# A change to a kernel

A Trainium2 kernel in raw Bass. Each change is traced through the code before it is run; then its result is given, and at the end why.

## The inputs

From the reference program:

~~~python
D_MODEL = 1024
BATCH = 1
SEQ = 512
DEPTH = 1
HEAD_DIM = 64
ATTN_GROUPS = ((128, 1), (512, 4), (2048, 16))
N_GROUPS = len(ATTN_GROUPS)
ATTN_HEADS_PER_GROUP = 4
ATTN_GROUP_WIDTH = ATTN_HEADS_PER_GROUP * HEAD_DIM
Q_BLOCK = 128
ROPE_THETA = 10000.0
RWKV_HEADS = 8
RWKV_WIDTH = RWKV_HEADS * HEAD_DIM
DECAY_LORA = 32
ICLR_LORA = 32
GATE_LORA = 96
RWKV_GN_EPS = 64e-5
D_FF = 4 * D_MODEL
PLE_DIM = 256
NORM_EPS = 1e-6
ATTN_QKV_COLS = 3 * N_GROUPS * ATTN_GROUP_WIDTH
RWKV_SPLITS = (RWKV_WIDTH, 2 * RWKV_WIDTH, 3 * RWKV_WIDTH,
               3 * RWKV_WIDTH + DECAY_LORA, 3 * RWKV_WIDTH + DECAY_LORA + ICLR_LORA)
RWKV_COLS = 3 * RWKV_WIDTH + DECAY_LORA + ICLR_LORA + GATE_LORA
GATE_COLS = 2 * D_MODEL
IN_COLS = ATTN_QKV_COLS + RWKV_COLS + GATE_COLS
N_HEADS = 8
HEAD_DIM_2 = D_MODEL // (2 * N_HEADS)
V_DIM = 2 * HEAD_DIM_2
ATT_QK_WIDTH = N_HEADS * 2 * HEAD_DIM_2
ATT_V_WIDTH = N_HEADS * V_DIM
ROPE_DIM = HEAD_DIM_2 // 4
ROPE_THETA_2 = 500000.0
def setup_inputs(seed=0):
    out = dict(first_inputs(seed))
    for name, value in second_inputs(seed + 1).items():
        if name != "x":
            out[name + "_2"] = value
    return out
def setup_inputs(seed=0):
    import zlib
    import numpy as np
    out = dict(_drawn_inputs(seed))
    spreads = {}
    factors = {'rwkv_k_k': 6.808,
     'rwkv_k_a': 3.651,
     'rwkv_ln_w': 4.302,
     'rwkv_ln_b': 4.075,
     'mix_post_norm': 4.126,
     'ffn_pre_norm': 4.496,
     'ffn_post_norm': 4.948,
     'ple_post_norm': 5.343,
     'norm_attn_g_2': 7.651,
     'lam_q1_2': 8.0,
     'lam_k1_2': 8.0,
     'lam_q2_2': 7.937,
     'lam_k2_2': 5.943,
     'subln_g_2': 8.0,
     'norm_mlp_g_2': 4.869,
     'final_norm_g_2': 2.877}
    for name, (base, spread) in spreads.items():
        noise = np.random.default_rng([zlib.crc32(name.encode()), seed]).standard_normal(out[name].shape)
        drawn = base * np.exp(spread * noise) if base else spread * noise
        out[name] = __import__('jax').numpy.asarray(drawn.astype(out[name].dtype))
    for name, factor in factors.items():
        out[name] = (out[name] * factor).astype(out[name].dtype)
    return out
~~~

## The kernel

This version passes the check below. Parts that the changes do not touch are left out, as marked.

~~~python
from contextlib import ExitStack, contextmanager
import numpy as np
import concourse.bass as bass
from concourse import mybir
F32 = mybir.dt.float32
F32R = mybir.dt.float32r
I32 = mybir.dt.int32
ALU = mybir.AluOpType
ACT = mybir.ActivationFunctionType
P = 128
T = 512
D = 1024
KT = D // P
NT = T // P
# ... lines 15 to 20 left out
N_RWKV = 14
U_QKV = 0
U_LORA = U_QKV + N_QKV
U_RKV = U_LORA + 2
U_GATE = U_LORA + N_RWKV
U_UP = U_GATE + 2 * KT
# ... lines 27 to 30 left out
U_STEP = U_HEADS + 3
U_GATE2 = U_STEP + 32
N_EARLY = 6
U_OUT2 = U_GATE2 + 2 * KT - N_EARLY
# ... lines 35 to 40 stand in the diff
O_OUT = O_GATE + 2 * KT
O_FFN = O_OUT + KT
O_PLE = O_FFN + 48
O_HEADS = O_PLE + KT
# ... lines 45 to 50 stand in the diff
    if n == 7:
        kind = ("gate", 2 + qt)
    elif qt < 3:
        kind = ("head", 3 * (n + 1) + qt)
    elif n < 4:
        kind = ("pool", n)
# ... lines 57 to 64 stand in the diff
    return min((FILL_AHEAD + sum(FILL.values()) * hp + before) // KT, 2 * KT)
POST_NORMS = (1, 3, 4, 7)
INPUTS = (0, 2, None, 5, 6)
# ... lines 68 to 77 left out
MATS = ("ident", "ones", "head_ones", "head_mean")
SCAN_MASKS = ("pair_lower", "pair_upper", "before", "upto", "lvl1", "lvl2", "lvl3", "lvl4", "lvl5")
LAM_INIT = 0.8 - 0.6 * float(np.exp(-0.0))
def shape_constants():
# ... lines 82 to 92 left out
    row, col = i[:, None], i[None, :]
# ... lines 94 to 102 left out
    scan_masks = np.concatenate([m[n] for n in SCAN_MASKS], 1)
# ... lines 104 to 118 left out
    small = np.zeros((P, 68))
# ... lines 120 to 133 left out
    def do(self, instruction, name="chain"):
# ... lines 135 to 148 left out
        before = dict(self.count)
# ... lines 150 to 156 left out
def build(nc, a):
    ctx = ExitStack()
    with ctx:
        sems = {}
        def S(name):
            if name not in sems:
                sems[name] = ctx.enter_context(nc.semaphore(name))
            return sems[name]
        def sbuf(stack, name, shape, dt=F32):
            return stack.enter_context(nc.sbuf_tensor(name, shape, dt))
        h = sbuf(ctx, "h", [P, KT, T])
        raw = [sbuf(ctx, f"raw{i}", [P, KT, P]) for i in range(RING)]
        WH = [sbuf(ctx, f"w_high{i}", [P, KT, P], F32R) for i in range(RING)]
        WL = [sbuf(ctx, f"w_low{i}", [P, KT, P], F32R) for i in range(RING)]
        UH = sbuf(ctx, "u_high", [P, KT, T], F32R)
        UL = sbuf(ctx, "u_low", [P, KT, T], F32R)
        par = sbuf(ctx, "params", [P, N_PARAMS])
        mats = sbuf(ctx, "mats", [P, len(MATS) * P])
        small = sbuf(ctx, "small", [P, 68])
        rstd = sbuf(ctx, "rstd", [P, T])
        acc = sbuf(ctx, "acc", [P, T])
        roots = sbuf(ctx, "roots", [P, 2 * NT])
        sq = sbuf(ctx, "sq", [P, T])
        tmp = [sbuf(ctx, f"tmp{i}", [P, T]) for i in range(2)]
        PS = ctx.enter_context(nc.psum_tensor("PS", [P, 8, 512], F32))
        M = {n: mats[:, i * P:(i + 1) * P] for i, n in enumerate(MATS)}
        def col(name, j=0):
            return par[:, PARAM_COLS[name] + j:PARAM_COLS[name] + j + 1]
        def over(m, n=NT):
            return m.unsqueeze(1).to_broadcast([P, n, P])
        def blk(x):
            return x.rearrange("p (a b) -> p a b", b=P)
# ... lines 189 to 207 left out
        smask = sbuf(rw, "scan_masks", [P, len(SCAN_MASKS) * P])
        K_ = {n: smask[:, i * P:(i + 1) * P] for i, n in enumerate(SCAN_MASKS)}
        lora_w = sbuf(rw, "lora_w", [P, 512])
        lora_g = sbuf(rw, "lora_g", [P, 512])
# ... lines 212 to 251 left out
        aT = sbuf(b2, "attn_out2", [P, KT, T])
# ... lines 253 to 260 left out
        lamw = sbuf(b2w, "lam_work", [P, 8])
# ... lines 262 to 266 left out
        st2 = sbuf(b2w, "stats2", [P, 2, 8])
        pz, pa, pb = (sbuf(b2w, n, [P, 16 + T]) for n in ("pool_in", "pool_sum_a", "pool_sum_b"))
        b2p = ExitStack()
        DH = sbuf(b2p, "pool_high", [P, 4, T], F32R)
# ... lines 271 to 281 left out
        z_dram = nc.dram_tensor("z_spill", (N_RWKV, P, T), F32, kind="Internal").ap()
        gate_dram = nc.dram_tensor("gate_spill", (2 * KT, P, T), F32, kind="Internal").ap()
        def half_columns(x, l, half):
            return x.rearrange("p (q h b) -> p q h b", h=2, b=2 ** l)[:, :, half, :]
# ... lines 286 to 288 left out
            return S(f"out_evicted{o % 2}"), o // 2 + 1
        block = ctx.enter_context(nc.Block())
# ... lines 291 to 297 stand in the diff
                    sp.wait_ge(S("split_done"), g * RING + (s + 1 - RING))
                    sp.dma_start(raw[s][:], groups[g, s]).then_inc(S(f"raw_in{s}"), 16)
            for u in range((N_UNITS // RING) * RING, N_UNITS):
                sp.wait_ge(S("split_done"), u + 1 - RING)
                sp.dma_start(raw[u % RING][:], a["w"][u]).then_inc(S(f"raw_in{u % RING}"), 16)
            sp.wait_ge(S("stored"), 16 * KT)
        @block.gpsimd
        def _(pool):
            lane = Lane(pool, S, "pool")
            def split(s, arrived, free):
# ... lines 308 to 311 left out
                lane.do(nc.gpsimd.tensor_scalar(flat(WH[s][:]), flat(raw[s][:]), 1.0, 0.0, ALU.mult, ALU.add),
# ... lines 313 to 341 left out
        def _(pe):
            def mm(out, lhsT, rhs, start=True, stop=True):
                return nc.tensor.matmul(out, lhsT, rhs, start=start, stop=stop)
            def product(out, s, slices, high, low, wait_slice=None, start=True, stop=True, after_slice=None):
# ... lines 346 to 356 left out
            def unit(u, o, high, low, wait_slice=None, after_slice=None):
                pe.wait_ge(S("split_done"), u + 1)
                if u == U_STEP + POOLW_STEP + 1:
                    pe.wait_ge(S("pool_copied"), KT)
                if o >= 2:
                    pe.wait_ge(*evicted(o - 2))
                product(PS[:, o % 2, :], u % RING, ALL, high, low, wait_slice, after_slice=after_slice)\
                    .then_inc(S("units_done"), 1)
            class Filler:
                def __init__(self, u, o, n):
                    self.u, self.o, self.left, self.k = u, o, n * KT, 0
                def slices(self, n):
                    for _ in range(min(n, self.left)):
                        if self.k == 0:
                            pe.wait_ge(S("split_done"), self.u + 1)
                            pe.wait_ge(*evicted(self.o - 2))
                        x = product(PS[:, self.o % 2, :], self.u % RING, [(self.k, self.k)], UH, UL,
                                    start=self.k == 0, stop=self.k == KT - 1)
                        self.k, self.left = self.k + 1, self.left - 1
                        if self.k == KT:
                            x.then_inc(S("units_done"), 1)
                            self.k, self.u, self.o = 0, self.u + 1, self.o + 1
# ... lines 379 to 389 left out
            def keep_clock(n):
                for _ in range(n):
                    mm(PS[:, 2, 0:P], M["ones"], M["ones"])
            def spread(n):
                pe.wait_ge(S("diag_ready"), n + 1)
                mm(PS[:, 3, :], M["ones"], acc[:]).then_inc(S("rms_spread"), 1)
            def post_norm(n):
                keep_clock(10)
                pe.wait_ge(S("squares_summed"), KT * (POST_NORMS.index(n) + 1))
                sum_tokens(acc[:], True, True).then_inc(S("norm_summed"), 1)
# ... lines 400 to 403 left out
            def first_units(u, o, n, squares):
# ... lines 405 to 409 left out
                unit(u, o, UH, UL, lambda k: pe.wait_ge(S("u_low"), KT * INPUTS.index(n) + k + 1), add_squares)
                add_squares(KT - 1)
                unit(u + 1, o + 1, UH, UL, None, lambda k: spread(n) if k == 3 else None)
            def input_split(n):
                return lambda k: pe.wait_ge(S("u_low"), KT * n + k + 1)
            def after_qkv(o):
                pe.wait_ge(*evicted(o))
                if o < 12:
                    if o >= 2:
                        pe.wait_ge(S("roped"), o - 1)
                    mm(PS[:, 2 + o % 2, :], rot1[:], tmp[o % 2][:]).then_inc(S("rotated"), 1)
                else:
                    i = o - 12
                    if i >= 2:
                        pe.wait_ge(S("v_token"), i - 1)
                    for t in range(NT):
# ... lines 426 to 432 stand in the diff
                elif o > 1:
                    unit(U_QKV + o, O_QKV + o, UH, UL)
# ... lines 435 to 437 left out
            def scores(i):
                r, n = i // 4, i % 4
                half, row = n // 2, 64 * (n % 2)
# ... lines 441 to 446 left out
                for g in range(3):
                    q = aq[row:row + 64, 2 * g + half, r::4]
# ... lines 449 to 452 left out
            def turn_probs(i):
# ... lines 454 to 456 left out
                for j in range(6):
                    x = nc.tensor.transpose(PS[:, 4 + j // 4, (j % 4) * P:(j % 4 + 1) * P],
                                            sp1[i % 2][:, j * P:(j + 1) * P], M["ident"])
                x.then_inc(S("probs_turned"), 1)
            def values(i):
# ... lines 462 to 467 left out
                for j in range(6):
                    g, t = (0, j) if j < 4 else (j - 3, r)
# ... lines 470 to 485 stand in the diff
                pe.wait_ge(S("k_squared"), hp + 1)
                mm(PS[:, 2, :], M["head_ones"], sq[:]).then_inc(S("k_summed"), 1)
            def bonus_and_gate(hp):
# ... lines 489 to 505 stand in the diff
                    if n == 2:
                        pe.wait_ge(S("lora_used"), 3 * hp + 2)
# ... lines 508 to 511 left out
                    for t in range(NT):
                        x = nc.tensor.transpose(PS[:, bank, t * P:(t + 1) * P], src[:, t * P:(t + 1) * P], M["ident"])
                    x.then_inc(S("turned"), 1)
                def tokens(banks, lhsT, rhs, signal):
                    for t in range(NT):
                        b = slice(t * P, (t + 1) * P)
                        for e in range(2):
                            r = slice(64 * e, 64 * e + 64)
                            x = mm(PS[:, banks[e], b], lhsT[r, b], rhs[r, b])
                            if signal and t == NT - 1:
# ... lines 522 to 612 left out
                mm(PS[:, 5, :], M["head_mean"], FK[:]).then_inc(S("mean_done"), 1)
                gates.slices(FILL["mean"])
                pe.wait_ge(S("y_squared"), hp + 1)
                mm(PS[:, 4, :], M["head_mean"], sq[:]).then_inc(S("var_done"), 1)
# ... lines 617 to 631 left out
            for m in range(KT):
                unit(U_OUT + m, O_OUT + m, MH, ML,
                     (lambda k: pe.wait_ge(S("merged_low"), k + 1)) if m == 0 else None)
            post_norm(1)
            def feed_forward(U, O, norm, squares, high, low, hid):
                for half in range(2):
                    u, o = U + 32 * half, O + 24 * half
                    if half == 0:
                        first_units(u, o, norm, squares)
                        for j in range(2, 4):
                            unit(u + j, o + j, UH, UL)
# ... lines 643 to 654 stand in the diff
                                        start=w == 0, stop=w == 1).then_inc(S("units_done"), 1)
            feed_forward(U_FFN, O_FFN, 2, t8, FH, FL, 0)
            post_norm(3)
            for m in range(KT):
                unit(U_PLE + m, O_PLE + m, UH, UL, input_split(2) if m == 0 else None)
            post_norm(4)
            def after_heads(c, o):
# ... lines 662 to 664 left out
                src = tmp[o % 2]
                if c % 3 < 2:
                    x = mm(PS[:, 2, :], rot2[:], src[:])
                else:
                    for t in range(NT):
                        x = nc.tensor.transpose(PS[:, 2, t * P:(t + 1) * P], src[:, t * P:(t + 1) * P], M["ident"])
# ... lines 671 to 682 left out
            def turn_weights(i):
# ... lines 684 to 687 left out
                for j in range(qt + 1):
                    x = nc.tensor.transpose(PS[:, 3, j * P:(j + 1) * P], e2[i % 2][:, 0, j * P:(j + 1) * P], M["ident"])
                x.then_inc(S("weights_turned"), 1)
            def values2(i):
# ... lines 692 to 695 left out
                for j in range(qt + 1):
                    x = mm(PS[:, 6, qt * P:(qt + 1) * P], v2[n % 2][:, j, :], pt2[i % 2][:, j * P:(j + 1) * P],
                           j == 0, j == qt)
# ... lines 699 to 705 stand in the diff
                for m in range(KT):
                    pe.wait_ge(S("pooled_low"), m // 2 + 1)
                    if m == 0:
                        pe.wait_ge(*evicted(step_unit(POOLW_STEP - 1)[1]))
                        pe.wait_ge(*evicted(step_unit(POOLW_STEP - 2)[1]))
                    if m >= 2:
                        pe.wait_ge(S("pool_copied"), m - 1)
                    product(PS[:, m % 2, :], u % RING, [(m, m // 2)], DH, DL)\
                        .then_inc(S("pool_done") if m < KT - 1 else S("units_done"), 1)
            for o in range(3):
                if o == 0:
                    first_units(U_HEADS, O_HEADS, 5, t8)
                elif o > 1:
                    unit(U_HEADS + o, O_HEADS + o, UH, UL)
                after_heads(o, O_HEADS + o)
            for i in range(32 + 2):
# ... lines 722 to 724 left out
                if 1 <= i < 33:
                    (kind, c), o = step_unit(i - 1)
                    if kind == "head":
                        after_heads(c, o)
                if i < 32:
                    (kind, c), o = step_unit(i)
                    if kind == "pool_weights":
                        pool_products()
                    else:
                        unit(U_STEP + i, o, UH, UL)
                if 1 <= i < 33:
# ... lines 736 to 745 stand in the diff
            feed_forward(U_FFN2, O_FFN2, 6, aT, F2H, F2L, 32)
            post_norm(7)
        @block.scalar
        def _(act):
# ... lines 750 to 760 stand in the diff
            def split_high(n, m, gain, norm, squares=None):
                if gain:
                    f(UH[:, m, :], h[:, m, :], ACT.Identity, "u_high", scale=col(gain, m))
                else:
                    f(UH[:, m, :], h[:, m, :], ACT.Copy, "u_high")
                if norm is not None:
                    f(squares[:, m, :], h[:, m, :], ACT.Square, "squared")
            def square(src, norm, m):
                added = KT * POST_NORMS.index(norm) + m
                if added:
# ... lines 771 to 786 stand in the diff
                if i < 16:
                    p = 4 * (i % 2)
                    act.wait_ge(S("neg_max"), i + 1)
                    f(sp1[i % 2][:], sp1[i % 2][:], ACT.Exp, "exp1", scale=0.125, bias=st[:, p + 1:p + 2],
                      accum_out=st[:, p + 2:p + 3])
                if 1 <= i < 17:
# ... lines 793 to 795 left out
                    f(pt1[(i - 1) % 2][:], flat(PS[:, 4:6, :])[:, 0:768], ACT.Copy, "probs_copied")
                if i >= 2:
# ... lines 798 to 800 left out
                    f(oA[row, n // 2, r::4], PS[row, 6 + i % 2, 0:P], ACT.Copy, "o_copied")
                if i < N_RWKV:
                    act.wait_ge(*evicted(O_RWKV + i))
                    act.dma_start(z_dram[i], zs[i % 2][:]).then_inc(S(f"z_stored{i % 2}"), 16)
# ... lines 805 to 825 stand in the diff
                for j in range(stored[0], n):
                    act.wait_ge(*evicted(O_GATE + j))
                    act.dma_start(gate_dram[j], gs[j % 2][:]).then_inc(S(f"gate_stored{j % 2}"), 16)
                stored[0] = n
            def key_root(hp):
                act.wait_ge(S("kk_raw"), hp + 1)
                f(sq[:], kk, ACT.Square, "k_squared")
                act.wait_ge(S("k_summed"), hp + 1)
                f(sq[:], PS[:, 2, :], ACT.Sqrt, "k_root")
            def decays(hp):
                act.wait_ge(S("lora_done"), 3 * hp + 1)
                f(wsum, PS[:, 4, :], ACT.Sigmoid, "lora_used", bias=col("w0", hp))
                act.wait_ge(S("lora_done"), 3 * hp + 2)
                f(aa, PS[:, 5, :], ACT.Sigmoid, "lora_used", bias=col("a0", hp))
# ... lines 840 to 897 left out
            for m in range(2):
                f(PH[:, m, :], pf[:, m, :], ACT.Copy, "p_high")
# ... lines 900 to 907 left out
            def squash_gates(m):
                for j in range(2):
                    b = 2 * (m % 2) + j
                    act.wait_ge(S(f"gate_in{b}"), 16 * (m // 2 + 1))
                    f(gin[b][:], gin[b][:], ACT.Sigmoid, "gate_ready")
# ... lines 913 to 927 stand in the diff
                f(t8[:, m, :], PS[:, (O_OUT + m) % 2, :], ACT.Copy, lane.leaves(O_OUT + m))
            root(1)
            def feed_forward(U, O, high, hid, dst, norm):
                highs = high[:].rearrange("p (g j) t -> p g j t", j=4)
                outs = dst[:].rearrange("p (g j) t -> p g j t", j=2)
                for half in range(2):
                    o = O + 24 * half
                    with lane.loop(4, {"chain": 4, "hidden_high": 4}) as g:
                        for j in range(4):
                            act.wait_ge(S(f"out_evicted{(o + j) % 2}"), g * 2 + ((o + j) // 2 + 1))
                            f(tmp[j % 2][:], tmp[j % 2][:], ACT.Square)
                            f(highs[:, g, j, :], tmp[j % 2][:], ACT.Copy, "hidden_high")
                o += 16
                with lane.loop(4, {"squared": 2}) as g:
                    for j in range(2):
                        act.wait_ge(S(f"out_evicted{(o + j) % 2}"), g + ((o + j) // 2 + 1))
                        act.wait_ge(S("squares_summed"), g * 2 + (KT * POST_NORMS.index(norm) + j))
# ... lines 945 to 953 left out
            act.dma_start(pos[:], a["positions"].to_broadcast([P, T])).then_inc(S("block2_in"), 16)
            act.dma_start(rot2[:], a["rot2"]).then_inc(S("block2_in"), 16)
            act.dma_start(causal[:], a["causal"]).then_inc(S("block2_in"), 16)
            for j in range(4):
                act.dma_start(lam4[:, j, :], a[f"lam{j}"].to_broadcast([P, HD])).then_inc(S("block2_in"), 16)
# ... lines 959 to 963 left out
            with lane.loop(2, {"out_evicted0": 2, "out_evicted1": 2, "squared": 4}) as g:
                for j in range(4):
                    act.wait_ge(S("units_done"), g * 4 + (U_PLE + j + 1))
                    f(tmp[j % 2][:], PS[:, j % 2, :], ACT.Sigmoid, lane.leaves(O_PLE + j))
                    act.wait_ge(S("e_new"), g * 4 + (j + 1))
                    act.wait_ge(S("squares_summed"), g * 4 + (KT * POST_NORMS.index(4) + j))
                    f(sq[:], t8v[:, g, j, :], ACT.Square, "squared")
            root(4)
            act.wait_ge(S("lam_dots"), 2)
            f(lamw[:, 2:4], lamw[:, 0:2], ACT.Exp, "lam_exp")
            act.wait_ge(S("angles"), 2)
            f(table2[:, T:2 * T], table2[:, T:2 * T], ACT.Sin, "table2")
            f(table2[:, 0:T], table2[:, 0:T], ACT.Sin, "table2")
            for m in range(KT):
# ... lines 978 to 983 stand in the diff
                    act.wait_ge(S("neg_max2"), i + 1)
# ... lines 985 to 990 stand in the diff
                            act.wait_ge(S("pool_done"), m + 1)
# ... lines 992 to 1001 stand in the diff
                    f(gates2[:, g, :], gates2[:, g, :], ACT.Sigmoid, "gated")
                if 1 <= i < 33:
# ... lines 1004 to 1007 left out
                    f(pt2[(i - 1) % 2][:, 0:n], PS[:, 3, 0:n], ACT.Copy, "weights_copied")
                if i >= 2 and i % 4 == 1:
                    n = (i - 2) // 4
# ... lines 1011 to 1018 stand in the diff
                        act.wait_ge(*evicted(O_GATE2 + 2 * m + j - N_EARLY))
                        f(tmp[j][:], tmp[j][:], ACT.Sigmoid, "gated")
                act.wait_ge(S("merged"), KT + m + 1)
                f(M2H[:, m, :], gates2[:, 2 * m, :] if 2 * m < N_EARLY else tmp[0][:], ACT.Copy, "merged_high")
            for m in range(KT):
                act.wait_ge(*evicted(O_OUT2 + m))
                split_high(4, m, "mlp2", 6, aT)
# ... lines 1026 to 1031 left out
        def _(dve):
            lane = Lane(dve, S, "dve")
            def tt(out, x, y, op, name="chain"):
                lane.do(nc.vector.tensor_tensor(out, x, y, op), name)
            def ts(out, x, s1, op1, name="chain", s2=None, op2=ALU.bypass):
                if s2 is None:
                    lane.do(nc.vector.tensor_scalar(out, x, s1, None, op1), name)
                else:
                    lane.do(nc.vector.tensor_scalar(out, x, s1, s2, op1, op2), name)
            def stt(out, x, s, y, op1, op2, name="chain"):
                lane.do(nc.vector.scalar_tensor_tensor(out=out, in0=x, scalar=s, in1=y, op0=op1, op1=op2), name)
            def copy(out, x, name="chain"):
                lane.do(nc.vector.tensor_copy(out, x), name)
            def recip(out, x):
                lane.do(nc.vector.reciprocal(out, x))
            MUL, ADD, SUB = ALU.mult, ALU.add, ALU.subtract
# ... lines 1048 to 1071 left out
            def evict(o, u, dst):
                dve.wait_ge(S("units_done"), u + 1)
                tt(dst, PS[:, o % 2, :], rstd[:], MUL, lane.leaves(o))
# ... lines 1075 to 1115 left out
            for m in range(2):
                dve.wait_ge(S("o_high"), m + 1)
                tt(OL[:, m, :], oA[:, m, :], OH[:, m, :].bitcast(F32), SUB, "o_low")
# ... lines 1119 to 1123 left out
            ts(omka[:], par[:, PARAM_COLS["k_a"]:PARAM_COLS["k_a"] + 4], -1.0, MUL, s2=1.0, op2=ADD)
            def shift(b, j, out, n):
                dve.wait_ge(S(f"z_in{b}"), 16 * n)
                tt(tmp[0][:], zp[b][:, 0:T], zp[b][:, 1:T + 1], SUB)
                stt(out, tmp[0][:], col("mu", j), zp[b][:, 1:T + 1], MUL, ADD, "shifted")
            taken = [0]
            def take_gates(n):
                for j in range(taken[0], n):
                    if j >= 2:
# ... lines 1133 to 1138 stand in the diff
                return x.rearrange("p (c t) -> p c t", c=8)
            def rkv(hp):
                shift(1, 4 + hp, ks, hp + 2)
                if hp:
                    dve.wait_ge(S("wu_done"), 2 * hp)
                ts(kk, ks, col("k_k", hp), MUL, "kk_raw")
                shift(0, hp, rs, hp + 2)
                shift(2, 8 + hp, vs[:], hp + 1)
            def sum_decay(hp):
                dve.wait_ge(S("lora_used"), 3 * hp + 1)
                lane.do(nc.vector.tensor_tensor_scan(
                    ip, flat(restart[:]), wsum, 0.0, MUL, ADD), "decay_summed")
            def adjust_k(hp):
                dve.wait_ge(S("lora_used"), 3 * hp + 2)
                ts(tmp[0][:], aa, col("k_a", hp), MUL, s2=omka[:, hp:hp + 1], op2=ADD)
                tt(ks, ks, tmp[0][:], MUL)
# ... lines 1155 to 1175 left out
            def finish_pair(hp):
                dve.wait_ge(S("y_root"), hp + 1)
                recip(sq[:], sq[:])
                tt(tmp[0][:], tmp[0][:], sq[:], MUL)
                ts(tmp[0][:], tmp[0][:], col("ln_w", hp), MUL, s2=col("ln_b", hp), op2=ADD)
                tt(tmp[0][:], tmp[0][:], bonus[:], ADD)
                if hp < 3:
                    bonuses(hp + 1)
                tt(tmp[1][:], tmp[0][:], gt[:], MUL, "y_final")
                dve.wait_ge(S("y_high"), hp + 1)
# ... lines 1186 to 1191 stand in the diff
            weigh_rk(0)
            scale_a(0)
            scale_b()
# ... lines 1195 to 1197 left out
            take_gates(FILL_AHEAD // KT)
            for hp in range(4):
                dve.wait_ge(S("turned"), 4 * hp + 3)
                copy(Vt[:], blk(PS[:, 5, :]), "token_d")
                dve.wait_ge(S("turned"), 4 * hp + 4)
                copy(Kt[:], blk(PS[:, 4, :]), "token_d")
# ... lines 1204 to 1211 left out
                    lane.ahead(nc.vector.tensor_tensor(lt, blk(PS[:, 3 + 2 * e, :]), over(K_["before"]), MUL),
                               "lower_masked")
                    dve.wait_ge(S("lower_masked"), n + 1)
                    lane.ahead(nc.vector.tensor_tensor(x, x, over(M["ident"]), ADD), "x_started")
                    dve.wait_ge(S("lower_masked"), n + 2)
                    tt(y, lt, over(K_["pair_upper"]), MUL)
                    lane.ahead(nc.vector.tensor_tensor(y, y, over(M["ident"]), ADD), "inverse_ready")
# ... lines 1219 to 1252 left out
                    lane.ahead(nc.vector.tensor_tensor(g, g, over(M["ident"], 3), ADD), "chunks_ready")
# ... lines 1254 to 1309 left out
            def feed_forward(U, O, low, high, dst, hid, norm, add_first):
# ... lines 1311 to 1313 left out
                for half in range(2):
                    u, o = U + 32 * half, O + 24 * half
                    with lane.loop(4, {"out_evicted0": 2, "out_evicted1": 2, "hidden_low": 4}) as g:
                        for j in range(4):
# ... lines 1318 to 1320 left out
                            dve.wait_ge(S("hidden_high"), g * 4 + (hid + 16 * half + j + 1))
# ... lines 1322 to 1356 left out
            for j in range(2):
                lane.do(nc.vector.tensor_tensor_reduce(
                    out=lam4[:, 2 * j, :], in0=lam4[:, 2 * j, :], in1=lam4[:, 2 * j + 1, :], scale=1.0, scalar=0.0,
                    op0=MUL, op1=ADD, accum_out=lamw[:, j:j + 1]), "lam_dots")
            plev = ple[:].rearrange("p (g j) t -> p g j t", j=4)
            t8v = t8[:].rearrange("p (g j) t -> p g j t", j=4)
            lane.do(nc.vector.memset(acc[:], 0.0))
            with lane.loop(2, {"e_new": 4, "squares_summed": 4}) as g:
                for j in range(4):
                    dve.wait_ge(S(f"out_evicted{j % 2}"), g * 2 + ((O_PLE + j) // 2 + 1))
                    tt(t8v[:, g, j, :], tmp[j % 2][:], plev[:, g, j, :], MUL, "e_new")
                    dve.wait_ge(S("squared"), g * 4 + (KT * 4 + j + 1))
                    tt(acc[:], acc[:], sq[:], ADD, "squares_summed")
            norm_scale(4)
            dve.wait_ge(S("lam_exp"), 1)
            tt(lamw[:, 4:5], lamw[:, 2:3], lamw[:, 3:4], SUB)
# ... lines 1373 to 1378 stand in the diff
                if c % 3 == 2:
                    copy(v2[n % 2][:], blk(PS[:, 2, :]), "head_input")
                else:
                    tt(rt2[:], tmp[o % 2][:], cosv, MUL)
                    tt(tmp[o % 2][:], PS[:, 2, :], sinv, MUL)
# ... lines 1384 to 1398 stand in the diff
                finish_head(o, O_HEADS + o)
            for i in range(32 + 2):
                n, qt = i // 4, i % 4
                if i < 32:
# ... lines 1403 to 1406 left out
                    for c in range(2):
                        lane.do(nc.vector.tensor_tensor_reduce(
                            out=e2[p][:, c, 0:w], in0=PS[:, 4 + c, 0:w], in1=causal[:, T - w:T], scale=1.0,
                            scalar=NEG, op0=ADD, op1=ALU.max, accum_out=st2[:, p, c:c + 1]), "masked2")
                    ts(st2[:, p, 2:4], st2[:, p, 0:2], -0.125, MUL, "neg_max2")
                if 1 <= i < 33:
# ... lines 1413 to 1419 stand in the diff
                    dve.wait_ge(S("exp2"), 2 * i)
                    recip(st2[:, p, 6:8], st2[:, p, 4:6])
                    tt(st2[:, p, 7:8], st2[:, p, 7:8], lamw[:, 5:6], MUL)
                    ts(e2[p][:, 1, 0:w], e2[p][:, 1, 0:w], st2[:, p, 7:8], MUL)
                    stt(e2[p][:, 0, 0:w], e2[p][:, 0, 0:w], st2[:, p, 6:7], e2[p][:, 1, 0:w], MUL, ADD, "weights2")
                if i < 32:
                    (kind, c), o = step_unit(i)
                    if kind == "head":
                        evict(o, U_STEP + i, tmp[o % 2][:])
                    elif kind == "gate":
# ... lines 1430 to 1441 stand in the diff
                else:
# ... lines 1443 to 1449 stand in the diff
                o = O_OUT2 + m
                dve.wait_ge(S("units_done"), U_OUT2 + m + 1)
                tt(h[:, m, :], h[:, m, :], PS[:, o % 2, :], ADD, lane.leaves(o))
# ... lines 1453 to 1461 left out
def kernel(**inputs):
# ... lines 1463 to 1466 left out
    def unit(w, c, n=P):
        w = w[:, c:c + n]
        if n < P:
            w = np.concatenate([w, np.zeros((D, P - n), w.dtype)], 1)
        return w.reshape(KT, P, P).transpose(1, 0, 2)
# ... lines 1472 to 1481 left out
        for half in range(2):
# ... lines 1483 to 1496 left out
    for i in range(32):
        kind, c = step_unit(i)[0]
# ... lines 1499 to 1527 left out
~~~

## The check

Each version is built for the chip and then run in the instruction-level simulator with its race detector on. The run must end, and the outputs must be finite and agree with the reference within bounds. A version can fail by a data race, a semaphore race, a deadlock, NaN or inf, wrong values, a read of memory that it has not written, or a refusal by the build. The simulator fills memory that was never written with NaN and refuses most reads of bytes that still belong to an earlier tile. The race detector takes semaphore waits and drains, with what follows from them, as order. Queue order serves between TensorE's matmuls and transposes, except in the row-tile case below; on another engine it does not order a compute instruction's write after an earlier compute instruction's read, whatever the distance. It also counts as data races, when nothing orders them, two engines on one PSUM bank and 32-partition quadrant, reads included; two matmuls from different row tiles of one tiling mode into one bank and quadrant; and two Pool instructions in which different Q7 cores both read or both write the same 16 partitions, the cores being counted from each operand's start partition. A wait on an engine's compute instruction covers its earlier compute instructions. Most reads of SBUF or PSUM bytes last written under another tensor's name are refused, padding included.

## Change 1, to the kernel above

~~~diff
--- before.py
+++ after.py
@@ -35,6 +35,7 @@
 U_FFN2 = U_OUT2 + KT
 N_UNITS = U_FFN2 + 64
 RING = 4
+START_CLOCK = 24
 O_QKV = 0
 O_RWKV = O_QKV + N_QKV
 O_GATE = O_RWKV + N_RWKV
@@ -45,6 +46,7 @@
 O_GATE2 = O_HEADS + 3 + 31
 O_OUT2 = O_GATE2 + 2 * KT - N_EARLY
 O_FFN2 = O_OUT2 + KT
+POOL_SPLIT_STEPS = (7, 11, 15, 19)
 POOLW_STEP = 19
 def step_unit(i):
     n, qt = i // 4, i % 4
@@ -57,8 +59,8 @@
     else:
         kind = ("pool_weights", 0) if n == 4 else ("gate", n - 5)
     return kind, O_HEADS + 3 + i - (i > POOLW_STEP)
-FILL_AHEAD = 16
-FILL = {"lower": 8, "mv": 1, "wu": 1, "chunks": 6, "states": 6, "y": 2, "mean": 2, "var": 2}
+FILL_AHEAD = 24
+FILL = {"lower": 7, "mv": 1, "wu": 1, "chunks": 6, "states": 6, "y": 2, "mean": 2, "var": 1}
 def gates_done(hp, place):
     names = list(FILL)
     before = sum(FILL[n] for n in names[:names.index(place) + 1])
@@ -291,7 +293,10 @@
         @block.sync
         def _(sp):
             groups = a["w"][0:(N_UNITS // RING) * RING].rearrange("(g s) p k n -> g s p k n", s=RING)
-            for s in range(RING):
+            sp.dma_start(raw[0][:], a["w"][0]).then_inc(S("raw_in0"), 16)
+            for m in range(1, KT, 2):
+                sp.dma_start(h[:, m, :], a["x"][:, m, :]).then_inc(S(f"x_in{m}"), 16)
+            for s in range(1, RING):
                 sp.dma_start(raw[s][:], a["w"][s]).then_inc(S(f"raw_in{s}"), 16)
             with sp.Fori(1, N_UNITS // RING, 1) as g:
                 for s in range(RING):
@@ -426,7 +431,8 @@
                         src = tmp[o % 2][:, t * P:(t + 1) * P] if i < 2 else tmp[o % 2][:, t::4]
                         x = nc.tensor.transpose(PS[:, 4 + o % 2, t * P:(t + 1) * P], src, M["ident"])
                     x.then_inc(S("v_turned"), 1)
-            pe.wait_ge(S("consts_in"), 48)
+            pe.wait_ge(S("consts_in"), 32)
+            keep_clock(START_CLOCK)
             for o in range(N_QKV):
                 if o == 0:
                     first_units(U_QKV, O_QKV, 0, aq)
@@ -470,16 +476,18 @@
                     x = mm(out, av[:, t, g, n * 64:(n + 1) * 64], pt1[i % 2][:, j * P:(j + 1) * P],
                            j == 0, j == 5)
                 x.then_inc(S("o_done"), 1)
+            gates = Filler(U_GATE, O_GATE, 2 * KT)
             for i in range(16 + 2):
                 if i < 16:
                     scores(i)
                 if i < N_RWKV:
                     unit(U_LORA + i, O_RWKV + i, UH, UL)
+                elif i < 16:
+                    gates.slices(4)
                 if 1 <= i < 17:
                     turn_probs(i - 1)
                 if i >= 2:
                     values(i - 2)
-            gates = Filler(U_GATE, O_GATE, 2 * KT)
             def lora(bank, w, x, rows, hp):
                 mm(PS[:, bank, :], w[rows, hp * P:(hp + 1) * P], x[rows, :]).then_inc(S("lora_done"), 1)
             def key_norm(hp):
@@ -489,17 +497,16 @@
                 pe.wait_ge(S("rk_ready"), hp + 1)
                 mm(PS[:, 6, :], M["head_ones"], tmp[1][:]).then_inc(S("rk_summed"), 1)
                 lora(7, lora_g, lg, slice(0, 96), hp)
-            gates.slices(KT)
+            gates.slices(6)
             pe.wait_ge(S("lora_in"), 2)
             pe.wait_ge(S("scan_consts_in"), 64)
             pe.wait_ge(S("o_copied"), 16)
             lora(4, lora_w, la, slice(0, 32), 0)
             lora(5, lora_w, la, slice(32, 64), 0)
-            gates.slices(2)
             key_norm(0)
-            gates.slices(2)
+            gates.slices(5)
             bonus_and_gate(0)
-            gates.slices(FILL_AHEAD - KT - 4)
+            gates.slices(FILL_AHEAD - 8 - 6 - 5)
             for hp in range(4):
                 for n, (src, bank) in enumerate(((FA, 2), (FB, 3), (vs, 5), (FK, 4))):
                     pe.wait_ge(S("scaled"), 4 * hp + (1, 2, 2, 4)[n])
@@ -643,12 +650,14 @@
                         units_loop(u + 4, o + 4, 12, UH, UL)
                     else:
                         units_loop(u, o, 16, UH, UL)
-                    pe.wait_ge(S("hidden_low"), hid + 16 * (half + 1))
+                    pe.wait_ge(S("hidden_low"), hid + 16 * half + 8)
                     u, o = u + 16, o + 16
                     with pe.Fori(0, 4, 1) as g:
                         for j in range(2):
                             pe.wait_ge(S(f"out_evicted{(o + j) % 2}"), g + (o + j) // 2)
                             for w in range(2):
+                                if j == 0 and w == 1:
+                                    pe.wait_ge(S("hidden_low"), hid + 16 * (half + 1))
                                 pe.wait_ge(S("split_done"), g * 4 + (u + 2 * j + w + 1))
                                 product(PS[:, (o + j) % 2, :], (u + 2 * j + w) % RING,
                                         [(k, 8 * w + k) for k in range(KT)], high, low,
@@ -699,7 +708,14 @@
                 x.then_inc(S("a_done"), 1)
             def head_sum(n):
                 pe.wait_ge(S("a_squared"), n + 1)
-                mm(PS[:, 7, :], M["ones"], sq[:]).then_inc(S("a_summed"), 1)
+                if n:
+                    pe.wait_ge(S("a_scaled"), n)
+                for t in range(NT):
+                    x = mm(PS[:, 7, t:t + 1], sq[:, t * P:(t + 1) * P], M["ones"][:, 0:1])
+                x.then_inc(S("a_summed"), 1)
+            def head_spread(n):
+                pe.wait_ge(S("a_diag"), n + 1)
+                mm(PS[:, 7, :], M["ones"], acc[:]).then_inc(S("a_spread"), 1)
             def pool_products():
                 u = U_STEP + POOLW_STEP
                 pe.wait_ge(S("split_done"), u + 1)
@@ -736,10 +752,15 @@
                     turn_weights(i - 1)
                 if i >= 2:
                     values2(i - 2)
-                    if i % 4 == 1:
-                        head_sum((i - 2) // 4)
-            for g in range(N_EARLY, 2 * KT):
-                unit(U_GATE2 + g - N_EARLY, O_GATE2 + g - N_EARLY, UH, UL)
+                if i >= 6 and i % 4 == 2:
+                    head_sum((i - 6) // 4)
+                if i >= 7 and i % 4 == 3:
+                    head_spread((i - 7) // 4)
+            head_sum(7)
+            unit(U_GATE2, O_GATE2, UH, UL)
+            head_spread(7)
+            for g in range(1, 2 * KT - N_EARLY):
+                unit(U_GATE2 + g, O_GATE2 + g, UH, UL)
             for m in range(KT):
                 unit(U_OUT2 + m, O_OUT2 + m, M2H, M2L,
                      (lambda k: pe.wait_ge(S("merged_low"), KT + k + 1)) if m == 0 else None)
@@ -750,11 +771,11 @@
             lane = Lane(act, S, "act")
             def f(out, in_, func, name="chain", **more):
                 lane.do(nc.scalar.activation(out, in_, func, **more), name)
-            act.dma_start(h[:, 0:4, :], a["x"][:, 0:4, :]).then_inc(S("x_in0"), 16)
             act.dma_start(par[:], a["params"]).then_inc(S("consts_in"), 16)
-            act.dma_start(small[:], a["small"]).then_inc(S("consts_in"), 16)
-            act.dma_start(h[:, 4:8, :], a["x"][:, 4:8, :]).then_inc(S("x_in1"), 16)
             act.dma_start(mats[:], a["mats"]).then_inc(S("consts_in"), 16)
+            for m in range(0, KT, 2):
+                act.dma_start(h[:, m, :], a["x"][:, m, :]).then_inc(S(f"x_in{m}"), 16)
+            act.dma_start(small[:], a["small"]).then_inc(S("small_in"), 16)
             act.dma_start(table1[:], a["table1"]).then_inc(S("table1_in"), 16)
             act.dma_start(rot1[:], a["rot1"]).then_inc(S("table1_in"), 16)
             act.dma_start(masks1[:], a["masks1"]).then_inc(S("masks1_in"), 16)
@@ -771,16 +792,17 @@
                     act.wait_ge(S("squares_summed"), added)
                 f(sq[:], src, ACT.Square, "squared")
             def root(n):
+                if n == 0:
+                    act.wait_ge(S("small_in"), 16)
                 f(roots[:, 0:NT], small[:, 4:4 + NT], ACT.Sqrt)
                 act.wait_ge(S("norm_summed"), n + 1)
                 f(roots[:, 0:NT], PS[:, 4:8, 0], ACT.Sqrt, "rooted", scale=1.0 / D, bias=small[:, 1:2])
                 if n not in POST_NORMS:
                     act.wait_ge(S("rms_spread"), n + 1)
                     f(rstd[:], PS[:, 3, :], ACT.Copy, "rstd_ready")
-            act.wait_ge(S("consts_in"), 48)
-            for m in range(KT):
-                if m % 4 == 0:
-                    act.wait_ge(S(f"x_in{m // 4}"), 16)
+            act.wait_ge(S("consts_in"), 32)
+            for m in range(KT):
+                act.wait_ge(S(f"x_in{m}"), 16)
                 split_high(0, m, "mix_pre", 0, aq)
             root(0)
             for i in range(16 + 2):
@@ -805,21 +827,22 @@
             for m in range(2):
                 f(OH[:, m, :], oA[:, m, :], ACT.Copy, "o_high")
             act.wait_ge(S("o_low"), 2)
-            act.dma_start(smask[:], a["scan_masks"]).then_inc(S("scan_consts_in"), 16)
-            act.dma_start(lora_w[0:32, :], a["w2"]).then_inc(S("scan_consts_in"), 16)
-            act.dma_start(lora_w[32:64, :], a["a2"]).then_inc(S("scan_consts_in"), 16)
-            act.dma_start(lora_g[0:96, :], a["g2"]).then_inc(S("scan_consts_in"), 16)
             for i in range(2):
                 act.wait_ge(S(f"z_stored{i}"), 16 * (N_RWKV // 2))
             def load_z(j, b):
                 act.dma_start(zp[b][:, 1:T + 1], z_dram[j]).then_inc(S(f"z_in{b}"), 16)
             def load_rkv(hp):
-                for b in range(3):
+                for b in range(3 if hp else 2):
                     if hp or b < 2:
                         act.wait_ge(S("shifted"), b + 1 if hp == 0 else 3 * hp + (1, 0, 2)[b])
                     load_z(2 + 3 * hp + b, b)
             load_z(0, 0)
             load_z(1, 1)
+            load_z(4, 2)
+            act.dma_start(lora_w[0:32, :], a["w2"]).then_inc(S("scan_consts_in"), 16)
+            act.dma_start(lora_w[32:64, :], a["a2"]).then_inc(S("scan_consts_in"), 16)
+            act.dma_start(lora_g[0:96, :], a["g2"]).then_inc(S("scan_consts_in"), 16)
+            act.dma_start(smask[:], a["scan_masks"]).then_inc(S("scan_consts_in"), 16)
             load_rkv(0)
             stored = [0]
             def store_gates(n):
@@ -913,15 +936,15 @@
             load_gates(0)
             load_gates(1)
             squash_gates(0)
-            squash_gates(1)
-            for m in range(KT):
+            for m in range(KT):
+                if m + 1 < KT:
+                    squash_gates(m + 1)
                 act.wait_ge(S("units_done"), U_UP + m + 1)
                 f(ple[:, m, :], PS[:, 4 + 3 * (m % 2), :], ACT.Copy, "ple_copied")
                 act.wait_ge(S("merged"), m + 1)
                 f(MH[:, m, :], gin[2 * (m % 2)][:], ACT.Copy, "merged_high")
                 if m + 2 < KT:
                     load_gates(m + 2)
-                    squash_gates(m + 2)
             for m in range(KT):
                 act.wait_ge(S("units_done"), U_OUT + m + 1)
                 square(PS[:, (O_OUT + m) % 2, :], 1, m)
@@ -978,6 +1001,9 @@
                 updated(2, m)
                 split_high(3, m, "attn2", 5, t8)
             root(5)
+            def head_root(n):
+                act.wait_ge(S("a_summed"), n + 1)
+                f(roots[:, 0:NT], PS[:, 7, 0:NT], ACT.Sqrt, "a_root", scale=1.0 / P, bias=small[:, 1:2])
             for i in range(32 + 2):
                 if i < 32:
                     p, n = i % 2, P * (i % 4 + 1)
@@ -985,6 +1011,10 @@
                     for c in range(2):
                         f(e2[p][:, c, 0:n], e2[p][:, c, 0:n], ACT.Exp, "exp2", scale=0.125,
                           bias=st2[:, p, 2 + c:3 + c], accum_out=st2[:, p, 4 + c:5 + c])
+                if i in POOL_SPLIT_STEPS:
+                    j = POOL_SPLIT_STEPS.index(i)
+                    act.wait_ge(S("pool_diff"), j + 1)
+                    f(DH[:, j, :], pz[:, 16:16 + T], ACT.Copy, "pool_high")
                 if i == POOLW_STEP:
                     for m in range(KT):
                         if m < KT - 1:
@@ -992,10 +1022,6 @@
                         else:
                             act.wait_ge(S("units_done"), U_STEP + POOLW_STEP + 1)
                         f(poolT[:, m, :], PS[:, m % 2, :], ACT.Identity, "pool_copied", scale=col("pool_scale", m))
-                if 1 <= i < 33 and step_unit(i - 1)[0][0] == "pool":
-                    j = step_unit(i - 1)[0][1]
-                    act.wait_ge(S("pool_diff"), j + 1)
-                    f(DH[:, j, :], pz[:, 16:16 + T], ACT.Copy, "pool_high")
                 if 1 <= i < 33 and step_unit(i - 1)[0][0] == "gate":
                     (_, g), o = step_unit(i - 1)
                     act.wait_ge(*evicted(o))
@@ -1011,8 +1037,10 @@
                     act.wait_ge(S("a_done"), 4 * n + 4)
                     f(aT[:, n, :], PS[:, 6, :], ACT.Copy, "a_copied")
                     f(sq[:], aT[:, n, :], ACT.Square, "a_squared")
-                    act.wait_ge(S("a_summed"), n + 1)
-                    f(sq[:], PS[:, 7, :], ACT.Sqrt, "a_root", scale=1.0 / P, bias=small[:, 1:2])
+                if i >= 6 and i % 4 == 2:
+                    head_root((i - 6) // 4)
+                    f(lamw[:, 7:8], small[:, 0:1], ACT.Exp)
+            head_root(7)
             for m in range(KT):
                 for j in range(2):
                     if 2 * m + j >= N_EARLY:
@@ -1133,6 +1161,7 @@
                         dve.wait_ge(S(f"gate_stored{j % 2}"), 16 * (j // 2))
                     evict(O_GATE + j, U_GATE + j, gs[j % 2][:])
                 taken[0] = n
+            take_gates(1)
             shift(0, 12, la[:], 1)
             shift(1, 13, lg[:], 1)
             def ch(x):
@@ -1186,6 +1215,7 @@
                 tt(YL[:, hp, :], tmp[1][:], YH[:, hp, :].bitcast(F32), SUB, "rwkv_out")
                 take_gates(gates_done(hp, "var"))
             rkv(0)
+            take_gates(2)
             normalize_k(0)
             sum_decay(0)
             adjust_k(0)
@@ -1373,6 +1403,14 @@
             ts(lamw[:, 5:6], lamw[:, 4:5], LAM_INIT, ADD, s2=-1.0, op2=MUL)
             ts(lamw[:, 6:7], col("subln"), 1.0 - LAM_INIT, MUL)
             update_all("ple_post", 3, "attn2", 5)
+            def head_diag(n):
+                dve.wait_ge(S("a_root"), n + 1)
+                recip(roots[:, NT:2 * NT], roots[:, 0:NT])
+                tt(blk(acc[:]), over(M["ident"]), roots[:, NT:2 * NT].unsqueeze(2).to_broadcast([P, NT, P]), MUL,
+                   "a_diag")
+            def head_scale(n):
+                dve.wait_ge(S("a_spread"), n + 1)
+                stt(aT[:, n, :], aT[:, n, :], lamw[:, 6:7], PS[:, 7, :], MUL, MUL, "a_scaled")
             def finish_head(c, o):
                 n = c // 3
                 dve.wait_ge(S("head_turned"), c + 1)
@@ -1384,15 +1422,17 @@
                     tt((q2, k2)[c % 3][n % 2][:], rt2[:], tmp[o % 2][:], ADD, "head_input")
             for z in (pz, pa, pb):
                 lane.do(nc.vector.memset(z[:, 0:16], 0.0))
-            def pool_windows(j):
-                cur, w = pz, (2, 4, 8, 16)[j]
-                for l in range(j + 1):
-                    nxt = (pa, pb)[l % 2]
-                    tt(nxt[:, 16:16 + T], cur[:, 16:16 + T], cur[:, 16 - 2 ** l:16 - 2 ** l + T], ADD)
-                    cur = nxt
-                tt(cur[:, 16:32], cur[:, 16:32], small[:, 4 + 16 * j:20 + 16 * j], MUL)
-                ts(cur[:, 32:16 + T], cur[:, 32:16 + T], 1.0 / w, MUL)
-                tt(pz[:, 16:16 + T], cur[:, 16:16 + T], pz[:, 16:16 + T], SUB, "pool_diff")
+            def pool_windows(j, part):
+                out = (pa, pb)[j % 2]
+                for l in ((0, 1), (2, 3), (), ())[part]:
+                    if l <= j:
+                        cur, nxt = (pz if l == 0 else (pa, pb)[(l - 1) % 2]), (pa, pb)[l % 2]
+                        tt(nxt[:, 16:16 + T], cur[:, 16:16 + T], cur[:, 16 - 2 ** l:16 - 2 ** l + T], ADD)
+                if part == 2:
+                    tt(out[:, 16:32], out[:, 16:32], small[:, 4 + 16 * j:20 + 16 * j], MUL)
+                    ts(out[:, 32:16 + T], out[:, 32:16 + T], 1.0 / (2, 4, 8, 16)[j], MUL)
+                if part == 3:
+                    tt(pz[:, 16:16 + T], out[:, 16:16 + T], pz[:, 16:16 + T], SUB, "pool_diff")
             dve.wait_ge(S("table2"), 2)
             for o in range(3):
                 evict(O_HEADS + o, U_HEADS + o, tmp[o % 2][:])
@@ -1413,7 +1453,8 @@
                     (kind, c), o = step_unit(i - 1)
                     if kind == "head":
                         finish_head(c, o)
-                    if kind == "pool":
+                    if i in POOL_SPLIT_STEPS:
+                        c = POOL_SPLIT_STEPS.index(i)
                         dve.wait_ge(S("pool_high"), c + 1)
                         tt(DL[:, c, :], pz[:, 16:16 + T], DH[:, c, :].bitcast(F32), SUB, "pooled_low")
                     p, w = (i - 1) % 2, P * ((i - 1) % 4 + 1)
@@ -1430,12 +1471,15 @@
                         evict(o, U_STEP + i, gates2[:, c, :])
                     elif kind == "pool":
                         evict(o, U_STEP + i, pz[:, 16:16 + T])
-                        pool_windows(c)
-                if i >= 2 and i % 4 == 1:
-                    n = (i - 2) // 4
-                    dve.wait_ge(S("a_root"), n + 1)
-                    recip(sq[:], sq[:])
-                    stt(aT[:, n, :], aT[:, n, :], lamw[:, 6:7], sq[:], MUL, MUL)
+                if 3 <= i < 3 + 16:
+                    pool_windows((i - 3) // 4, (i - 3) % 4)
+                if i >= 6 and i % 4 == 2:
+                    head_diag((i - 6) // 4)
+                if i >= 7 and i % 4 == 3:
+                    head_scale((i - 7) // 4)
+            head_diag(7)
+            evict(O_GATE2, U_GATE2, tmp[0][:])
+            head_scale(7)
             for m in range(KT):
                 if 2 * m < N_EARLY:
                     x, y = gates2[:, 2 * m, :], gates2[:, 2 * m + 1, :]
@@ -1443,7 +1487,8 @@
                     x, y = tmp[0][:], tmp[1][:]
                     for j in range(2):
                         g = 2 * m + j - N_EARLY
-                        evict(O_GATE2 + g, U_GATE2 + g, (x, y)[j])
+                        if g:
+                            evict(O_GATE2 + g, U_GATE2 + g, (x, y)[j])
                 dve.wait_ge(S("gated"), 2 * m + 2)
                 merge(m, KT, x, y, aT[:, m, :], poolT[:, m, :], M2H, M2L)
             for m in range(KT):
~~~

### Trace

1. Hunks in order.
 - Constants: START_CLOCK, POOL_SPLIT_STEPS, FILL_AHEAD 16 to 24, "lower" 8 to 7, "var" 2 to 1.
 - SP: `raw[0]`, then odd slices of `h` on `x_in{m}`, then `raw[1..3]`.
 - PE: `consts_in` 32, `keep_clock` into bank 2, Filler in attention steps 14 and 15, new slice counts, an earlier wait level on `hidden_low`, `head_sum` on columns of bank 7, `head_spread`, a new tail.
 - ACT: loads reordered, `small_in`, z loads before scan constants, `squash_gates` shifted, `head_root`, pool split moved, a one-column Exp into `lamw[:, 7:8]`.
 - DVE: `take_gates(1)` and `take_gates(2)` added, `head_diag`, `head_scale`, `pool_windows` in four parts, O_GATE2 evicted early.

2. Input loads. Even m of `h` come from ACT and odd m from SP, so all eight slices are written. ACT waits `x_in{m}` at 16 before each `split_high`; each semaphore counts one DMA. `par` and `mats` give `consts_in` 32, a full count. `small` is first read in `root(0)`, behind `small_in` 16. Later DVE reads of `small` (pool windows) follow ACT's `root(0)` through `rooted` and the steps after it. `keep_clock(24)` reads only `M["ones"]`, covered by 32; its bank 2 is next written by PE itself.

3. Filler totals. 7+1+1+6+6+2+2+1 = 26 and 24 + 4*26 = 128 = 16*8, so all gates are still covered. Printed slices before the pair loop: 4+4 (i = 14, 15), 6, 5, then 24-8-6-5 = 5; the sum is 24. How the left-out PE lines split FILL["lower"] = 7 is not shown.

4. Can the early Filler stall? At i = 14, slice 0 waits `evicted(O_GATE - 2)`, the z unit 12, evicted in step 12's work. The 8th slice at i = 15 raises `units_done`. `slices(6)` begins gate 1 behind `evicted(O_GATE - 1)`. `slices(5)` after `key_norm(0)` runs slices 14 to 18; slice 16 opens gate 2 and waits `evicted(O_GATE)`, supplied by DVE's `take_gates(1)` before its first shift. That evict needs only gate 0's `units_done`. No cycle there.

5. `take_gates(2)` after `rkv(0)` needs gate 1, finished after `key_norm(0)`. That needs `k_squared`, which ACT gives after `kk_raw`, emitted inside `rkv(0)`. PE's loras need `lora_in`, from the two shifts, earlier on DVE. So PE gets to slice 15 without anything behind `take_gates(2)`.

6. `take_gates(FILL_AHEAD // KT)` is now `take_gates(3)`: j = 2 waits `gate_stored0` at 16. ACT's `store_gates` must have stored gate 0 by then; it waits only for `evicted(O_GATE)`, already given. Its call site is in lines left out. Gate 2 itself is complete on PE at slice 23, after `bonus_and_gate(0)`, whose `rk_ready` comes from `weigh_rk(0)`, before the call. Printed lines give no cycle.

7. Does the earlier write of `gs[0]` hit live bytes? DVE has by then waited `o_high` 2, after `o_copied` 16, so attention reads by PE are finished. The placement of `gs` is left out; no printed line shows an overlap.

8. z loads. `load_z(4, 2)` is the same z_dram[2+0+2] that `load_rkv(0)` used for b = 2, and now b stops at 2 for hp = 0. `z_in2` reaches 16 for `shift(2, 8, vs, 1)`. Both `z_stored` waits precede it. Scan constants still total 64 before PE's wait.

9. `squash_gates`: m = 0 has squash 0 before the loop, then squash 1 ahead of the `merged` 1 wait; m = 1 squashes 2, loaded at the end of trip 0; trip 7 squashes none. `gate_ready` order is unchanged and merge m always finds its pair sigmoided.

10. `hidden_low`. w = 0 reads hidden 0..7 (`8 * w + k`), behind +8; w = 1 reads 8..15, behind `hid + 16 * (half + 1)` at j = 0, w = 1. For j = 1, w = 0 that wait is already past. The bank is guarded by `out_evicted`. The missing 8 come from ACT and DVE work on units already done, so PE pausing there blocks no producer.

11. Pool split by hand. pz is evicted at i = 3, 7, 11, 15. Window 0 runs at 3, 4, 5, 6 with `pool_diff` at 6; ACT copies DH[0] at i = 7 and DVE forms DL[0] at 7 before the evict of that step, so pz is free. Window 3: parts at 15..18, split at 19. Buffers for j = 3: pz to pa, pa to pb, pb to pa, pa to pb; `out` = pb. j = 2 ends in pa. The math matches the old chain. At 19, ACT's split precedes its `pool_done` loop, and PE's `pooled_low` 4 comes from DVE before its `exp2` wait. ACT's earlier exp2 needs `neg_max2` 20, which DVE emits before waiting `pool_high`. It advances.

12. Head norm shapes: lhsT `sq[:, t*P:...]`, rhs `ones[:, 0:1]`, output [128, 1]: token sums on partitions, in four disjoint columns. Each matmul starts its own group, so clearing bits over the bank (the Trainium skill's PSUM page) leaves the earlier columns' data. Sqrt of sum/128 + eps, reciprocal, diagonal, ones product: 1/rms on every partition. `stt` has one PSUM tensor input, which the Trainium skill's PSUM page allows.

13. Head order for n = 0: ACT `a_squared` at i = 5; PE `head_sum` at 6; ACT `head_root` at 6; DVE `head_diag` at 6; PE `head_spread` at 7; DVE `head_scale` at 7. For n = 1, bank 7 is rewritten after `a_scaled` 1, and `sq` is rewritten at i = 9 after ACT passed `a_summed` 1. `roots` is rewritten only after `a_summed` 2, which follows `a_scaled` 1. `acc` is rewritten after `a_spread` 1. The spread's bank write follows ACT's read via `a_root` and `a_diag`. Closed by `pe.wait_ge(S("a_scaled"), n)`.

14. Tail. n = 7 would be i = 34 and 35, so it is written out. PE: `head_sum(7)`, gate 0, `head_spread(7)`. DVE: `head_diag(7)`, evict gate 0, `head_scale(7)`. PE's gate 0 waits an evict of step 30; gate 2 waits O_GATE2's evict, already issued. Later norm sums touch bank 7 only after PE waits for O_GATE2+1's evict, which DVE makes after `head_scale(7)`. At m = 3, `if g:` skips the second evict of gate 0, and `tmp[0]` still holds it provided `merge` works on its x and y only; its body is left out. The order of `leaves` stays increasing.

15. `lamw[:, 7:8]` is inside [P, 8] and no printed line reads it; `small[:, 0:1]` is loaded.

16. Weighing: no printed line gives a race, cycle or wrong index. The riskiest new access is bank 7, shared by sum, root, spread and scale, closed by the `a_scaled`, `a_diag` and `a_spread` waits. Doubt remains on the left-out splits of "lower", the store call and the place of `gs`. The forecast is a pass.

Verdict before the run: it passes the check (chance of passing: 75 in 100).

### Result

The version passed the check.

## Why change 1 passed

A near version failed with a data race:

~~~text
RaceCondition: Single-core race (core 0)
WRITE(stats2) without proper synchronization with prior op WRITE(stats2) which is Activation instruction #526, but this WRITE is only synchronized with Activation instructions through #525.
Prior Instruction I-8828 : ACT Activation wait:S[a_root]>=5 out=[dt.float32@stats2_set:[[16, 128], [1, 1]]] in=[dt.float32@small_set:[[68, 128], [1, 1]], 0, 1, 0] func=ActivationFunctionType.Exp  update:S[act_chain]++1
[cut]
~~~

From that version to this one:

~~~diff
--- before.py
+++ after.py
@@ -1040,5 +1040,5 @@
                 if i >= 6 and i % 4 == 2:
                     head_root((i - 6) // 4)
-                    f(st2[:, 0, 0:1], small[:, 0:1], ACT.Exp)
+                    f(lamw[:, 7:8], small[:, 0:1], ACT.Exp)
             head_root(7)
             for m in range(KT):
~~~

The easiest place to break was ACT's added one-column Exp after `head_root`. `f(lamw[:, 7:8], small[:, 0:1], ACT.Exp)` writes a spare column: `lamw` is `[P, 8]`, and the printed lines use only columns 0 to 6.

The near version wrote `st2[:, 0, 0:1]`, which DVE fills through `accum_out=st2[:, p, c:c + 1]` at every even step. The message names ACT #526, the Exp waiting `a_root`>=5, hence n = 4, i = 22. The unnamed later write is likely DVE's `masked2` at i = 24. Before it DVE waits `a_root` 5 (likely #525) and, at i = 23, `exp2` 46, raised before the Exp. Neither covers the Exp.

For n = 0 to 3, steps 6, 10, 14 and 18 are followed by DVE's `pool_high` wait at 7, 11, 15 and 19, on an ACT instruction after the Exp. Step 23 is not in `POOL_SPLIT_STEPS`, which fits the first report at n = 4.

The deciding rule is the task's and the message's: a wait on an engine's compute instruction covers that instruction and the engine's earlier compute instructions, not later ones. Bank 7's reuse is ordered by `a_scaled`, `a_root`, `a_diag` and `a_spread`.

On a chip. No chip run of this version is shown, and a pass in the simulator leaves that open.

The trace in hindsight. Step 15 decided it: it found `lamw[:, 7:8]` in bounds and read by no printed line. It did not note that no other engine writes the column, nor that no printed line on another engine waits on this Exp itself, the exact point of the near failure. Step 16 ranked bank 7 as the riskiest access instead; its chain in steps 12 to 14 recounts correctly. Steps 3, 6, 7 and 14 rested partly on left-out lines (the split of "lower", the store call, the place of `gs`, the body of `merge`); the pass settles those doubts for the simulator.

To carry over. When a change adds a dummy compute instruction on one engine, with its own wait behind it as `lane.do` gives here, check that its output bytes (in PSUM, its bank and quadrant) are touched by no other engine, or that it is ordered after the other engine's earlier accesses and the other engine's later accesses are ordered after it, by waits or drains and what follows from them (such as a wait on that instruction or a later compute instruction of its engine), on every trip, including trips where an unrelated wait no longer happens.
